# A change to a kernel

A Trainium2 kernel in raw Bass for eight cores. Each change is traced through the code before it is run; then its result is given, and at the end why.

## The reference

~~~python
import math
import jax, jax.numpy as jnp
from jax import lax
import numpy as np
D_MODEL = 1024
BATCH = 8
SEQ = 2048
DEPTH = 4
DEC_BATCH = 128
DEC_SEQ = 8
PAST_LEN = 16384
PAGE_SIZE = 128
N_MIXERS = 2
POOL_WINDOWS = (2, 4, 8, 16)
POOL_GROUPS = len(POOL_WINDOWS)
POOL_GW = D_MODEL // POOL_GROUPS
POOL_MAXW = max(POOL_WINDOWS)
POOL_BUF = POOL_MAXW - 1
GLA_HEADS = 4
GLA_DK = D_MODEL // 2
GLA_DV = D_MODEL
GLA_DKH = GLA_DK // GLA_HEADS
GLA_DVH = GLA_DV // GLA_HEADS
GLA_GATE_RANK = 16
GLA_GATE_TEMP = 16.0
GLA_CHUNK = 32
GLA_IN = 2 * GLA_DK + 2 * GLA_DV + GLA_GATE_RANK
D_FF = ((8 * D_MODEL + 3 * 256 - 1) // (3 * 256)) * 256
N_POOL_LAYERS = (DEPTH + 1) // 2
N_GLA_LAYERS = DEPTH // 2
EPS = 1e-6
kernel_name = "pool_gla_hybrid_decoder_step"
def rmsnorm(x, g):
    xf = x.astype(jnp.float32)
    y = xf * lax.rsqrt(jnp.mean(xf * xf, axis=-1, keepdims=True) + EPS)
    return y.astype(x.dtype) * g
def swiglu(h, w1, w3, w2):
    return (jax.nn.silu(h @ w1) * (h @ w3)) @ w2
def pool_mixer(u, ctx, pos, w_pool, scale):
    B, T, D = u.shape
    ext = jnp.concatenate([jnp.zeros((B, 1, D), u.dtype), ctx.astype(u.dtype), u], axis=1)
    cs = jnp.cumsum(ext.astype(jnp.float32), axis=1)
    lag = jnp.concatenate(
        [cs[:, POOL_MAXW - w:POOL_MAXW - w + T, g * POOL_GW:(g + 1) * POOL_GW]
         for g, w in enumerate(POOL_WINDOWS)], axis=-1)
    sums = (cs[:, POOL_MAXW:] - lag).reshape(B, T, POOL_GROUPS, POOL_GW)
    wins = jnp.array(POOL_WINDOWS, dtype=jnp.int32)
    counts = jnp.minimum(pos[:, None] + 1, wins[None, :]).astype(jnp.float32)
    pooled = sums / counts[None, :, :, None]
    diff = (pooled - u.astype(jnp.float32).reshape(B, T, POOL_GROUPS, POOL_GW)).astype(u.dtype)
    y = jnp.einsum('btgc,gcd->btgd', diff, w_pool).reshape(B, T, D) * scale
    new_ctx = ext[:, -POOL_BUF:]
    return y, new_ctx
def gla_recurrence(q, k, v, log_a, S0):
    B, T, H, _ = q.shape
    C = min(GLA_CHUNK, T)
    n = -(-T // C)
    pad = n * C - T
    def prep(t):
        t = jnp.pad(t.astype(jnp.float32), ((0, 0), (0, pad), (0, 0), (0, 0)))
        return t.reshape(B, n, C, H, t.shape[-1]).transpose(1, 0, 3, 2, 4)
    qs, ks, vs, gs = prep(q), prep(k), prep(v), prep(log_a)
    mask = jnp.tril(jnp.ones((C, C), dtype=bool))[:, :, None]
    def step(S, inp):
        qc, kc, vc, gc = inp
        b = jnp.cumsum(gc, axis=2)
        diff = b[:, :, :, None, :] - b[:, :, None, :, :]
        decay = jnp.exp(jnp.where(mask, diff, -jnp.inf))
        A = jnp.einsum('bhid,bhjd,bhijd->bhij', qc, kc, decay)
        o = jnp.einsum('bhij,bhjv->bhiv', A, vc) + jnp.einsum('bhid,bhdv->bhiv', qc * jnp.exp(b), S)
        b_last = b[:, :, -1:, :]
        S_new = jnp.exp(b_last[:, :, 0, :, None]) * S + jnp.einsum('bhjd,bhjv->bhdv', kc * jnp.exp(b_last - b), vc)
        return S_new, o
    S_fin, os_ = lax.scan(step, S0.astype(jnp.float32), (qs, ks, vs, gs))
    o = os_.transpose(1, 0, 3, 2, 4).reshape(B, n * C, H, -1)[:, :T]
    return o, S_fin
def gla_mixer(u, S0, w_in, w_a2, b_a, norm_w, w_o):
    B, T, _ = u.shape
    proj = u @ w_in
    q = proj[..., :GLA_DK].reshape(B, T, GLA_HEADS, GLA_DKH) * (GLA_DKH ** -0.5)
    k = proj[..., GLA_DK:2 * GLA_DK].reshape(B, T, GLA_HEADS, GLA_DKH)
    v = proj[..., 2 * GLA_DK:2 * GLA_DK + GLA_DV].reshape(B, T, GLA_HEADS, GLA_DVH)
    r = proj[..., 2 * GLA_DK + GLA_DV:2 * GLA_DK + 2 * GLA_DV]
    a_low = proj[..., 2 * GLA_DK + 2 * GLA_DV:]
    log_a = (jax.nn.log_sigmoid((a_low @ w_a2 + b_a).astype(jnp.float32)) / GLA_GATE_TEMP)
    log_a = log_a.reshape(B, T, GLA_HEADS, GLA_DKH)
    o, S = gla_recurrence(q, k, v, log_a, S0)
    o = o * lax.rsqrt(jnp.mean(o * o, axis=-1, keepdims=True) + EPS)
    o = o.astype(u.dtype) * norm_w.reshape(GLA_HEADS, GLA_DVH)
    o = o.reshape(B, T, GLA_DV) * jax.nn.silu(r)
    return o @ w_o, S.astype(S0.dtype)
def trunk(x, pool_ctx, gla_S, pos, norm_mix, norm_ffn, norm_final, pool_w, pool_scale,
          gla_w_in, gla_w_a2, gla_b_a, gla_norm, gla_w_o, ffn_w1, ffn_w3, ffn_w2):
    new_pool, new_gla = [], []
    for i in range(DEPTH):
        h = rmsnorm(x, norm_mix[i])
        j = i // N_MIXERS
        if i % N_MIXERS == 0:
            y, c = pool_mixer(h, pool_ctx[j], pos, pool_w[j], pool_scale[j])
            new_pool.append(c)
        else:
            y, S = gla_mixer(h, gla_S[j], gla_w_in[j], gla_w_a2[j], gla_b_a[j], gla_norm[j], gla_w_o[j])
            new_gla.append(S)
        x = x + y
        x = x + swiglu(rmsnorm(x, norm_ffn[i]), ffn_w1[i], ffn_w3[i], ffn_w2[i])
    return rmsnorm(x, norm_final), jnp.stack(new_pool), jnp.stack(new_gla)
def setup_inputs(seed: int = 0) -> dict:
    key = jax.random.key(seed)
    ks = jax.random.split(key, 20)
    f32 = jnp.float32
    nrm = lambda k, shape, s: jax.random.normal(k, shape, f32) * s
    return {
        "x_prompt": nrm(ks[0], (BATCH, SEQ, D_MODEL), 1.0),
        "x_sample": nrm(ks[1], (DEC_BATCH, DEC_SEQ, D_MODEL), 1.0),
        "state_pool": nrm(ks[2], (N_POOL_LAYERS, DEC_BATCH, POOL_BUF, D_MODEL), 1.0),
        "state_gla": nrm(ks[3], (N_GLA_LAYERS, DEC_BATCH, GLA_HEADS, GLA_DKH, GLA_DVH), 0.3),
        "norm_mix": 1.0 + nrm(ks[4], (DEPTH, D_MODEL), 0.02),
        "norm_ffn": 1.0 + nrm(ks[5], (DEPTH, D_MODEL), 0.02),
        "norm_final": 1.0 + nrm(ks[6], (D_MODEL,), 0.02),
        "pool_w": nrm(ks[7], (N_POOL_LAYERS, POOL_GROUPS, POOL_GW, POOL_GW), POOL_GW ** -0.5),
        "pool_scale": 1.0 + nrm(ks[8], (N_POOL_LAYERS, D_MODEL), 0.1),
        "gla_w_in": nrm(ks[9], (N_GLA_LAYERS, D_MODEL, GLA_IN), D_MODEL ** -0.5),
        "gla_w_a2": nrm(ks[10], (N_GLA_LAYERS, GLA_GATE_RANK, GLA_DK), GLA_GATE_RANK ** -0.5),
        "gla_b_a": nrm(ks[11], (N_GLA_LAYERS, GLA_DK), 0.1),
        "gla_norm": 1.0 + nrm(ks[12], (N_GLA_LAYERS, GLA_DV), 0.02),
        "gla_w_o": nrm(ks[13], (N_GLA_LAYERS, GLA_DV, D_MODEL), GLA_DV ** -0.5),
        "ffn_w1": nrm(ks[14], (DEPTH, D_MODEL, D_FF), D_MODEL ** -0.5),
        "ffn_w3": nrm(ks[15], (DEPTH, D_MODEL, D_FF), D_MODEL ** -0.5),
        "ffn_w2": nrm(ks[16], (DEPTH, D_FF, D_MODEL), D_FF ** -0.5),
    }
def reference(x_prompt, x_sample, state_pool, state_gla, norm_mix, norm_ffn, norm_final, pool_w, pool_scale,
              gla_w_in, gla_w_a2, gla_b_a, gla_norm, gla_w_o, ffn_w1, ffn_w3, ffn_w2):
    B, T = x_prompt.shape[0], x_prompt.shape[1]
    Bs, Ts = x_sample.shape[0], x_sample.shape[1]
    pos_prompt = jnp.arange(T, dtype=jnp.int32)
    pos_sample = PAST_LEN + jnp.arange(Ts, dtype=jnp.int32)
    pool0 = jnp.zeros((N_POOL_LAYERS, B, POOL_BUF, D_MODEL), x_prompt.dtype)
    gla0 = jnp.zeros((N_GLA_LAYERS, B, GLA_HEADS, GLA_DKH, GLA_DVH), jnp.float32)
    y_prompt, new_pool_prompt, new_gla_prompt = trunk(
        x_prompt, pool0, gla0, pos_prompt, norm_mix, norm_ffn, norm_final, pool_w, pool_scale,
        gla_w_in, gla_w_a2, gla_b_a, gla_norm, gla_w_o, ffn_w1, ffn_w3, ffn_w2)
    y_sample, new_pool_sample, new_gla_sample = trunk(
        x_sample, state_pool, state_gla, pos_sample, norm_mix, norm_ffn, norm_final, pool_w, pool_scale,
        gla_w_in, gla_w_a2, gla_b_a, gla_norm, gla_w_o, ffn_w1, ffn_w3, ffn_w2)
    return (y_prompt, y_sample, new_pool_prompt, new_gla_prompt, new_pool_sample, new_gla_sample)
~~~

## The kernel

This version passes the check below. Parts that the changes do not touch are left out, as marked.

~~~python
import contextlib
import collections
import numpy as np
import concourse.bass as bass
import concourse.mybir as mybir
from concourse.bass_utils import run_bass_kernel_spmd
F32 = mybir.dt.float32
BF16 = mybir.dt.bfloat16
AF = mybir.ActivationFunctionType
ALU = mybir.AluOpType
D = 1024
NC8 = 8
NCH = 8
# ... lines 14 to 16 left out
NT = SEQ + NSS * TS
# ... lines 18 to 21 left out
STS = [(0, 512), (512, 512), (1024, 512), (1536, 512), (2048, 128)]
SAMPLE = 4
# ... lines 24 to 27 left out
V_MIX = 0
# ... lines 29 to 33 left out
C_ID = 0
# ... lines 35 to 37 left out
C_IC = 400
NCONST = 460
# ... lines 40 to 42 left out
class Prog:
# ... lines 44 to 51 left out
        self.at = {e: 0.0 for e in self.ENGS}
# ... lines 53 to 57 left out
    def regions(ap):
# ... lines 59 to 77 left out
        if inner_s != 1 or nouter > 64:
            hi = f0 + sum((c - 1) * abs(s) for s, c in free) + 1
# ... lines 80 to 86 left out
        return ap.tensor.name.startswith("ps")
# ... lines 88 to 95 left out
        for lo, hi in ranges:
# ... lines 97 to 113 left out
    def add(self, eng, fn, reads=(), writes=(), is_dma=False, extra=(), took=0.3):
# ... lines 115 to 203 left out
    def finalize(self, nc, stack):
# ... lines 205 to 242 left out
        for ins in allins:
# ... lines 244 to 259 left out
            for k, (sem, val, d) in need_d.items():
# ... lines 261 to 263 left out
                ins.waits.append((sem, val))
# ... lines 265 to 268 left out
            for d in sorted(need_e.values(), key=lambda x: -x.uid):
                if known[d.eng] >= d.semval:
                    continue
                ins.waits.append((self.esem[d.eng], d.semval))
# ... lines 273 to 301 left out
class Step:
    __slots__ = ("fn", "need", "give", "urgent", "lane", "seq", "cells")
    def __init__(self, fn, need=(), give=(), urgent=False, lane=0):
        self.fn = fn
        self.urgent = urgent
        self.need = tuple(need)
        self.give = tuple(give)
        self.lane = lane
        self.seq = None
        self.cells = None
# ... lines 312 to 322 left out
class Ring:
# ... lines 324 to 334 left out
    def pump(self, most=None):
# ... lines 336 to 338 left out
        while most != 0 and self.free and self.todo:
            s = self.free.popleft()
            key, load = self.todo.popleft()
            self.held[key] = (s, load(s))
            most = most - 1 if most is not None else None
    def view(self, key):
        if self.still and key not in self.held:
            load = [f for k, f in self.todo if k == key][0]
# ... lines 347 to 351 left out
    def done(self, key):
        if self.still:
            return
        s, _ = self.held.pop(key)
# ... lines 356 to 360 left out
        for _ in range(k):
# ... lines 362 to 371 left out
def merge(P, banks, rings, counts, main, groups, slack, behind):
# ... lines 373 to 408 left out
    while True:
# ... lines 410 to 423 left out
        if heads:
# ... lines 425 to 429 left out
            if pick is None:
# ... lines 431 to 435 left out
                if cand:
                    t, _, s = min(cand)
# ... lines 438 to 446 left out
def build_program():
# ... lines 448 to 474 left out
    with stack:
        def sb(name, shape, dt):
            return stack.enter_context(nc.sbuf_tensor(name, list(shape), dt))
        xT = sb("xT", [128, NCH, NT], F32)
        hT = sb("hT", [128, NCH, NT], BF16)
# ... lines 480 to 485 left out
        cst = sb("cst", [128, NCONST], F32)
        smk = sb("smk", [128, NSCAN], BF16)
        idb = sb("idb", [128, 128], BF16)
# ... lines 489 to 498 left out
        class Area:
            def __init__(self, at):
                self.at = at
            def take(self, nbytes):
                r = self.at
                self.at += (nbytes + 127) // 128 * 128
                assert self.at <= ARENA_BYTES, self.at
                return r
            def f(self, n):
                o = self.take(4 * n)
                return arena[:, o // 4: o // 4 + n]
            def b(self, n):
                o = self.take(2 * n)
                return arena_b[:, o // 2: o // 2 + n]
# ... lines 513 to 519 left out
        def mm(out, lhsT, rhs, start=True, stop=True):
            k = many(rhs) * (4 if rhs.dtype == F32 else 1)
            return P.add("pe", lambda e: e.matmul(out, lhsT, rhs, start=start, stop=stop),
                         reads=[lhsT, rhs], writes=[out], took=max(k, 128) / 2400.0 + 0.003)
# ... lines 524 to 539 left out
        def tt(eng, out, in0, in1, op):
            return P.add(eng, lambda e: e.tensor_tensor(out, in0, in1, op), reads=[in0, in1], writes=[out],
                         took=dve_us(many(out)))
# ... lines 543 to 546 left out
        def stt(out, in0, scalar, in1, op0, op1):
            reads = [in0, in1] + ([] if isinstance(scalar, (int, float)) else [scalar])
            return P.add("dve", lambda e: e.scalar_tensor_tensor(out, in0, scalar, in1, op0, op1),
                         reads=reads, writes=[out], took=dve_us(many(out)) + 0.03)
        def scan(out, data0, data1, initial, op0, op1):
            reads = [data0, data1] + ([] if isinstance(initial, (int, float)) else [initial])
            return P.add("dve", lambda e: e.tensor_tensor_scan(out, data0, data1, initial, op0, op1),
                         reads=reads, writes=[out], took=dve_us(2 * many(out)))
        def cp(eng, out, in_):
            if eng == "act":
                return act(out, in_, AF.Copy)
            return P.add(eng, lambda e: e.tensor_copy(out, in_), reads=[in_], writes=[out], took=dve_us(many(out)))
        def memset(eng, out, val):
            return P.add(eng, lambda e: e.memset(out, val), writes=[out], took=dve_us(many(out)))
# ... lines 561 to 566 left out
        def vcol(base, idx):
            return vecs[:, base + idx: base + idx + 1]
# ... lines 569 to 572 left out
        ident = cst[:, C_ID:C_ID + 128]
# ... lines 574 to 586 left out
        def plan_ffn(p, l):
# ... lines 588 to 591 left out
            def rows(c0, g, m):
                def load(s):
                    v = s[:, 0:g * 256].rearrange("p (k n) -> p k n", k=g)
                    dma("pool", v, w2[l][c0 * 128:(c0 + g) * 128, m * 128:(m + 2) * 128]
                        .rearrange("(k p) n -> p k n", p=128))
                    return v
                return load
            def wide(c0, i):
                def load(s):
                    v = s.rearrange("p (k n) -> p k n", k=2)
                    dma("pool", v, w2[l][(c0 + 2 * i) * 128:(c0 + 2 * i + 2) * 128, :]
                        .rearrange("(k p) n -> p k n", p=128))
                    return v
# ... lines 605 to 615 left out
        def plan_gla(p, j):
            wi = w_in[j].rearrange("(k p) n -> p k n", p=128)
            def qk(h):
                def load(s):
                    v = s.rearrange("p (a k n) -> p a k n", a=2, k=8)
                    for a in range(2):
                        dma("pool", v[:, a], wi[:, :, a * 512 + h * 128:a * 512 + (h + 1) * 128])
                    return v
                return load
            def vr(h, base):
                def load(s):
                    v = s.rearrange("p (k n) -> p k n", k=8)
                    dma("pool", v, wi[:, :, base + h * 256:base + (h + 1) * 256])
                    return v
                return load
            def wo(h):
                def load(s):
                    v = s.rearrange("p (k n) -> p k n", k=2)
                    dma("pool", v, w_o[j][h * 256:(h + 1) * 256, :].rearrange("(k p) n -> p k n", p=128))
                    return v
                return load
# ... lines 637 to 641 left out
        def plan_pool(j):
            def load(s):
                v = s.rearrange("p (g k n) -> p g k n", g=4, k=2)
                dma("pool", v, pool_w[j].rearrange("g (k p) n -> p g k n", p=128))
                return v
            gring.plan(("pw", j), load)
        rsn = Count()
        counts = [rsn]
        def norm_stat_steps(t, got, need=(), lane=0):
            t0, n = STS[t]
            def sq(c):
                act(hT[:, c:c + 2, t0:t0 + n], xT[:, c:c + 2, t0:t0 + n], AF.Square, scale=1.0 / 32.0)
            def ones(cs):
                for c in cs:
                    mm(got["b"][:, 0:n], onesb[:, :], hT[:, c, t0:t0 + n], start=(c == 0), stop=(c == NCH - 1))
            def s2():
                got["b"] = banks.get()
                ones(range(0, 4))
            def s3():
                ones(range(4, 8))
                rs = rstd[rsn.next() % 2 if lane == 0 else lane % 2]
                act(rs[:, 0:n], got["b"][:, 0:n], AF.Ln, bias=EPS)
                act(rs[:, 0:n], rs[:, 0:n], AF.Exp, scale=-0.5)
                banks.put(got["b"])
                got["rs"] = rs
            return [Step(lambda c=c: sq(c), [("xm",) + k[1:] + (c + 1,) for k in need], lane=lane) for c in (0, 2, 4, 6)] + [
                Step(s2, lane=lane), Step(s3, lane=lane)]
        def weave(body, tail):
            at = len(body) - 4
            out = body[:at + 2]
            for i in range(2):
                out += [tail[i], body[at + 2 + i]]
            return out + tail[2:]
        def norm_steps(t, gbase, need=(), give=(), lane=0):
            t0, n = STS[t]
            got = {"rs": rstd[0]}
            def apply(cs):
                for c in cs:
                    stt(hT[:, c, t0:t0 + n], xT[:, c, t0:t0 + n], vcol(gbase, c), got["rs"][:, 0:n],
                        ALU.mult, ALU.mult)
            return norm_stat_steps(t, got, need, lane) + [
                Step(lambda: apply(range(0, 4)), urgent=True, lane=lane),
                Step(lambda: apply(range(4, 8)), give=give, urgent=True, lane=lane)]
        def ffn_steps(p, l, half, tanh):
            tiles = HALVES[half]
            steps = []
            nth = Count()
            counts.append(nth)
            def ab(bi, c0, pr, jj, t, last):
                t0, n = STS[t]
                j = 2 * pr + jj
                cs = slice(jj * 128, (jj + 1) * 128)
                st = {}
                def s1():
                    W1 = fring.view((p, bi, "w1", pr))
                    a = st["a"] = banks.get()
                    for k in range(NCH):
                        mm(a[:, 0:n], W1[:, k, cs], hT[:, k, t0:t0 + n], start=(k == 0), stop=(k == NCH - 1))
                    th = st["th"] = fth[nth.next() % 2]
                    if tanh:
                        act(th[:, 0:n], a[:, 0:n], AF.Tanh, scale=0.5)
                    else:
                        act(th[:, 0:n], a[:, 0:n], AF.Silu)
                        banks.put(a)
                    if last:
                        fring.done((p, bi, "w1", pr))
                def s2():
                    W3 = fring.view((p, bi, "w3", pr))
                    b = banks.get()
                    th = st["th"]
                    if tanh:
                        stt(th[:, 0:n], th[:, 0:n], 1.0, st["a"][:, 0:n], ALU.add, ALU.mult)
                        banks.put(st["a"])
                    for k in range(NCH):
                        mm(b[:, 0:n], W3[:, k, cs], hT[:, k, t0:t0 + n], start=(k == 0), stop=(k == NCH - 1))
                    tt("dve", gb[:, j, HCOL[t]:HCOL[t] + n], th[:, 0:n], b[:, 0:n], ALU.mult)
                    banks.put(b)
                    if last:
                        fring.done((p, bi, "w3", pr))
                need = [("fn", l, t)] if bi == 0 and j == 0 else []
                return [Step(s1, need), Step(s2)]
            def yy(bi, g, m, t, last, give):
                t0, n = STS[t]
                wide = p == 8 and bi == 3
                def s():
                    py = banks.get()
                    ms = slice((m % 2) * 128, (m % 2 + 1) * 128)
                    for j in range(g):
# ... lines 730 to 733 left out
                        mm(py[:, 0:n], wt, gb[:, j, HCOL[t]:HCOL[t] + n], start=(j == 0), stop=(j == g - 1))
                    x = xT[:, m, t0:t0 + n]
                    if tanh:
                        stt(x, py[:, 0:n], 0.5, x, ALU.mult, ALU.add)
                    else:
                        tt("dve", x, py[:, 0:n], x, ALU.add)
                    banks.put(py)
                    if last and wide:
                        if m == NCH - 1:
# ... lines 743 to 746 left out
                return Step(s, give=give)
            blocks = blocks_of(p)
            for bi, (c0, g) in enumerate(blocks):
                final = bi == len(blocks) - 1
                abs_ = {(pr, t): [x for jj in range(2) for x in ab(bi, c0, pr, jj, t, t == tiles[-1] and jj == 1)]
                        for pr in range(g // 2) for t in tiles}
                ys = {(m, t): yy(bi, g, m, t, t == tiles[-1] and (m % 2 == 1),
                                 ([("xm", l, t, m)] + [("x", l, t)] * (m == NCH - 1)) if final else ())
                      for m in range(NCH) for t in tiles}
                if p == 8 and final:
                    for t in tiles:
                        for pr in range(g // 2):
                            steps += abs_[pr, t]
                        steps += [ys[m, t] for m in range(NCH)]
                    continue
                if p == 1 and bi == 0:
                    for t in (0, 1):
                        for pr in range(g // 2):
                            steps += abs_[pr, t]
                        steps += [ys[m, t] for m in range(NCH)]
                    for pr in range(g // 2):
                        steps += abs_[pr, SAMPLE]
                    steps += [ys[m, SAMPLE] for m in range(NCH)]
                    continue
                if bi == 0:
                    order = [(pr, t) for t in tiles for pr in range(g // 2)]
                else:
                    order = [(pr, t) for pr in range(g // 2) for t in tiles]
                for o_ in order:
                    steps += abs_[o_]
                if final:
                    steps += [ys[m, t] for t in tiles for m in range(NCH)]
                else:
# ... lines 780 to 839 stand in the diff
            def grp(g):
                def s():
                    PW = gring.view(("pw", j))
                    for m in range(2):
                        pb = banks.get()
                        for k in range(2):
                            mm(pb[:, 0:n], PW[:, g, k, m * 128:(m + 1) * 128], hT[:, 2 * g + k, t0:t0 + n],
                               start=(k == 0), stop=(k == 1))
                        c = 2 * g + m
                        stt(xT[:, c, t0:t0 + n], pb[:, 0:n], vcol(V_PSC + j * 8, c), xT[:, c, t0:t0 + n],
                            ALU.mult, ALU.add)
                        banks.put(pb)
                return s
            return [Step(grp(g)) for g in range(4)]
        ebn = Count()
        counts.append(ebn)
        def pool_prompt_steps(l, si, need=()):
            j = l // 2
            t0, n = STS[si]
            got = {}
            def chunk(c):
                def s():
# ... lines 862 to 892 stand in the diff
            si = SAMPLE
            t0, n = STS[si]
            got = {}
            ES = ESF[:, 16:384].rearrange("p (b n) -> p b n", b=16)
            SW3 = SWN[:, :].rearrange("p (b n) -> p b n", b=16)
            def s0():
                for part, (r0, nr) in enumerate([(0, 128), (128, 112)]):
                    dma("sp", STG[part][0:nr, :], sp_in[j].rearrange("b r d -> (b r) d")[r0:r0 + nr, :])
                dma("sp", nps[j][:, 0:7, :], sp_in[j][:, 8:15, :])
                memset("dve", ESF[:, 0:16], 0.0)
            def ctx(c):
                def s():
                    pc = banks.get()
                    for part, (r0, nr) in enumerate([(0, 128), (128, 112)]):
                        mm(pc[:, r0:r0 + nr], STG[part][0:nr, c * 128:(c + 1) * 128], ident[0:nr, 0:nr])
                    cp("act", ES[:, :, 0:15], pc[:, 0:240].rearrange("p (b r) -> p b r", b=16))
                    banks.put(pc)
                return s
            def chunk(c):
# ... lines 912 to 919 stand in the diff
                        return
                    scan(SWN[:, :], ESF[:, 16:384], ESF[:, 16 - w:384 - w], 0.0, ALU.add, ALU.subtract)
                    stt(hT[:, c, t0:t0 + n].rearrange("p (b t) -> p b t", b=16), SW3[:, :, 15:23], 1.0 / w,
                        ES[:, :, 15:23], ALU.mult, ALU.subtract)
                return s
            def turn(c):
                def s():
                    if c % 4 == 0:
                        got["u"] = banks.get()
                    mm(got["u"][:, (c % 4) * 128:(c % 4 + 1) * 128], USc[:, :], ident)
                    if c % 4 == 3:
                        got["u%d" % (c // 4)] = got["u"]
                return s
            def outs():
                for half in range(2):
                    cp("act", STG[0][:, half * 512:(half + 1) * 512], got["u%d" % half][:, :])
                    banks.put(got["u%d" % half])
                for b in range(NSS):
                    dma("sp", nps[j][b, 7:15, :], STG[0][b * 8:(b + 1) * 8, :])
            steps = [Step(s0, urgent=True)] + norm_stat_steps(si, got, need)
            for c in range(NCH):
                steps += [Step(ctx(c)), Step(chunk(c), urgent=True), Step(turn(c))]
            return steps + pool_mm_steps(j, si) + [Step(outs)]
        def pool_out(j):
            def outp():
# ... lines 945 to 951 stand in the diff
                gring.done(("pw", j))
            return Step(outp)
        def pool_steps(l, half):
            steps = []
            for t in HALVES[half]:
                need = [("x", l - 1, t)] if l > 0 else []
                ns = norm_steps(t, V_FFN + l * 8, give=[("fn", l, t)])
                if t == SAMPLE:
                    steps += pool_sample_steps(l, need) + ns
                else:
                    steps += weave(pool_prompt_steps(l, t, need), ns)
            if half == 1:
                steps.append(pool_out(l // 2))
            return steps
        GA = Area(0)
        Ust = GA.f(1024).rearrange("p (h n) -> p h n", h=4)
        ec = GA.f(64).rearrange("p (h t n) -> p h t n", h=4, t=4)
        ecs = GA.f(16)
        e1 = GA.f(512)
        Ep = GA.f(512)
        qtb = [GA.b(512) for _ in range(2)]
        kt = GA.b(512)
        khtok = GA.b(512).rearrange("p (t n) -> p t n", t=4)
        At = GA.b(512).rearrange("p (t n) -> p t n", t=4)
        vt = GA.b(1024).rearrange("p (t n) -> p t n", t=4)
        sr = GA.b(1024).rearrange("p (c n) -> p c n", c=2)
        og = GA.b(1024).rearrange("p (c n) -> p c n", c=2)
        rs2 = GA.f(512)
        tmpf_o = [GA.take(2048) for _ in range(2)]
        tmpf = [arena[:, o // 4:o // 4 + 512] for o in tmpf_o]
        Sbf = GA.b(1280).rearrange("p (t n) -> p t n", t=5)
        S0f = [GA.f(512).rearrange("p (b n) -> p b n", b=2) for _ in range(3)]
        S0b = [GA.b(512).rearrange("p (b n) -> p b n", b=2) for _ in range(4)]
# ... lines 985 to 987 left out
        def gla_steps(p, l, half):
            j = l // 2
            tiles = HALVES[half]
# ... lines 991 to 996 left out
            if half == 0:
                steps.append(Step(gate_w, urgent=True, lane=2))
            def alow(t):
                t0, n = STS[t]
                def s():
                    pb = banks.get()
                    for k in range(NCH):
                        mm(pb[0:16, 0:n], WAL[:, k, :], hT[:, k, t0:t0 + n], start=(k == 0), stop=(k == NCH - 1))
                    cp("act", AL[0:16, HCOL[t]:HCOL[t] + n], pb[0:16, 0:n])
                    banks.put(pb)
                return Step(s, lane=2)
            for t in tiles:
                steps += norm_steps(t, V_MIX + l * 8, need=[("x", l - 1, t)], lane=2) + [alow(t)]
            units = [(h, t) for h in range(4) for t in tiles]
            def unit(i):
                h, t = units[i]
                t0, n = STS[t]
                nt = n // 128
                smp = t == SAMPLE
                tg0 = t0 // 128
                first, lastu = t in (0, 2), t == tiles[-1]
                qt = qtb[i % 2]
                mask = cst[:, C_MASK_S:C_MASK_S + 128] if smp else cst[:, C_MASK_P:C_MASK_P + 128]
# ... lines 1020 to 1026 left out
                def g1a():
                    X = B["X"] = banks.get()
                    mm(X[:, 0:n], WA[0:17, h * 128:(h + 1) * 128], AL[0:17, HCOL[t]:HCOL[t] + n])
# ... lines 1030 to 1033 left out
                def g2():
                    scan(e1[:, 0:n], sm, e1[:, 0:n], 0.0, ALU.mult, ALU.add)
                    act(Ep[:, 0:n], e1[:, 0:n], AF.Exp, scale=-1.0 / 16.0)
                    act(e1[:, 0:n], e1[:, 0:n], AF.Exp, scale=1.0 / 16.0)
                    if smp:
                        cp("dve", ecs[:, :], Ep[:, 7:128:8])
                    else:
                        cp("dve", ec[:, h, t, :], Ep[:, 127:512:128])
                def q():
                    b = banks.get()
                    for k in range(NCH):
                        mm(b[:, 0:n], W("qk")[:, 0, k, :], hT[:, k, t0:t0 + n], start=(k == 0), stop=(k == NCH - 1))
                    stt(qt[:, 0:n], b[:, 0:n], scale_q, Ep[:, 0:n], ALU.mult, ALU.mult)
                    banks.put(b)
                def k_():
                    b = banks.get()
                    for k in range(NCH):
                        mm(b[:, 0:n], W("qk")[:, 1, k, :], hT[:, k, t0:t0 + n], start=(k == 0), stop=(k == NCH - 1))
                    tt("dve", kt[:, 0:n], b[:, 0:n], e1[:, 0:n], ALU.mult)
                    banks.put(b)
                    drop("qk")
                def r(c):
                    def s():
                        b = banks.get()
                        for k in range(NCH):
                            mm(b[:, 0:n], W("r")[:, k, c * 128:(c + 1) * 128], hT[:, k, t0:t0 + n],
                               start=(k == 0), stop=(k == NCH - 1))
                        act(tmpf[c][:, 0:n], b[:, 0:n], AF.Tanh, scale=0.5)
                        stt(sr[:, c, 0:n], tmpf[c][:, 0:n], 1.0, b[:, 0:n], ALU.add, ALU.mult)
# ... lines 1063 to 1066 left out
                def v(half_):
                    def s():
                        ts_ = [x for x in (2 * half_, 2 * half_ + 1) if x < nt]
                        if ts_:
                            b = banks.get()
                            for i_, x in enumerate(ts_):
                                for k in range(NCH):
                                    mm(b[:, i_ * 256:(i_ + 1) * 256], hT[:, k, t0 + x * 128:t0 + (x + 1) * 128],
                                       W("v")[:, k, :], start=(k == 0), stop=(k == NCH - 1))
                            nn = len(ts_)
                            cp("act", vt[:, ts_[0]:ts_[0] + nn, :], b[:, 0:nn * 256].rearrange("p (t n) -> p t n", t=nn))
# ... lines 1078 to 1081 left out
                def a():
                    b = banks.get()
                    for x in range(nt):
                        sl = slice(x * 128, (x + 1) * 128)
                        mm(b[:, sl], kt[:, sl], qt[:, sl])
                    tt("dve", At[:, 0:nt, :], b[:, 0:n].rearrange("p (t n) -> p t n", t=nt),
                       mask.unsqueeze(1).broadcast_to([128, nt, 128]), ALU.mult)
                    banks.put(b)
                def tr():
                    b = banks.get()
                    for x in range(nt):
                        sl = slice(x * 128, (x + 1) * 128)
                        mm(b[:, sl], kt[:, sl], idb[:, :])
                    if smp:
                        cp("act", khs[:, :], b[:, 0:n])
                    else:
                        cp("act", khtok[:, 0:nt, :], b[:, 0:n].rearrange("p (t n) -> p t n", t=nt))
# ... lines 1099 to 1158 left out
                    def f():
                        for e in es:
                            for i_ in range(2):
                                b_ = 2 * e + i_
                                for c in range(2):
                                    mm(B["O"][c][:, b_ * 8:b_ * 8 + 8], S0b[e % 4][:, i_, c * 128:(c + 1) * 128],
                                       qt[:, b_ * 8:b_ * 8 + 8], start=False, stop=(b_ == NSS - 1))
                            if e < 4:
                                s0b_load(e + 4)
                        if es[-1] == 7:
                            osq()
                    return f
                def eighth(e):
                    def f():
                        Sf = S0f[e % 3]
                        q_ = e // 2
                        Db = banks.get()
                        mm(Db[:, :], khs[32 * q_:32 * q_ + 32, :], vm[32 * q_:32 * q_ + 32, (e % 2) * 2:(e % 2) * 2 + 2, :])
                        tt("dve", Sf, Sf, Db[:, :].rearrange("p (b n) -> p b n", b=2), ALU.add)
                        banks.put(Db)
                        for i_ in range(2):
                            b_ = 2 * e + i_
                            act(Sf[:, i_, :], Sf[:, i_, :], AF.Copy, scale=ecs[:, b_:b_ + 1])
                        dma("sp", ngs[j][2 * e:2 * e + 2, h].rearrange("b d v -> d b v"), Sf)
                        if e + 3 < 8:
                            s0f_load(e + 3)
# ... lines 1185 to 1199 left out
                def w(ms):
                    def s():
                        for m in ms:
                            py = banks.get()
                            for c in range(2):
                                mm(py[:, 0:n], W("o")[:, c, m * 128:(m + 1) * 128], og[:, c, 0:n],
                                   start=(c == 0), stop=(c == 1))
                            tt("dve", xT[:, m, t0:t0 + n], py[:, 0:n], xT[:, m, t0:t0 + n], ALU.add)
# ... lines 1208 to 1216 left out
            def st(*fns, urgent=False, lane=0):
# ... lines 1218 to 1221 left out
                if fs:
                    steps.append(Step(run, urgent=urgent, lane=lane))
            PR, BA, SS = 4, 3, 5
            st(U[0]["g1a"], U[0]["g1b"], lane=PR)
            st(U[0]["g2"], urgent=True, lane=PR)
            for i in range(len(U) + 1):
# ... lines 1228 to 1232 left out
                st(Bu.get("s"), urgent=True, lane=PR)
                if A and A["smp"]:
                    st(A["s0"], urgent=True, lane=BA)
# ... lines 1236 to 1248 left out
                st(Bu.get("g"), urgent=True, lane=BA)
# ... lines 1250 to 1258 left out
                if Bu and Bu["h"] == 3:
                    ns = norm_steps(Bu["t"], V_FFN + l * 8, give=[("fn", l, Bu["t"])], lane=BA)
                    steps.append(ns[0])
# ... lines 1262 to 1266 left out
                st(N.get("g2"), urgent=True, lane=PR)
# ... lines 1268 to 1271 left out
        FA = Area(0)
        ystg = [FA.f(1024) for _ in range(6)]
        dg = FA.f(1024).rearrange("p (c n) -> p c n", c=8)
        rst = [FA.f(32) for _ in range(2)]
        def final_steps(half):
            steps = []
            def gains():
                for c in range(NCH):
                    ts1("dve", dg[:, c, :], ident, vcol(V_FIN, c), ALU.mult)
            if half == 0:
                steps.append(Step(gains))
            def tile(t):
                t0, n = STS[t]
                nt = n // 128
                rs = rst[t % 2]
                got = {}
                def sq(c):
                    act(hT[:, c:c + 2, t0:t0 + n], xT[:, c:c + 2, t0:t0 + n], AF.Square, scale=1.0 / 32.0)
                def stat():
                    b = banks.get()
                    for x in range(nt):
                        for c in range(NCH):
                            mm(b[:, x * 8:x * 8 + 8], hT[:, c, t0 + x * 128:t0 + (x + 1) * 128], onesb[:, 0:8],
                               start=(c == 0), stop=(c == NCH - 1))
                    act(rs[:, 0:nt * 8], b[:, 0:nt * 8], AF.Ln, bias=EPS)
                    act(rs[:, 0:nt * 8], rs[:, 0:nt * 8], AF.Exp, scale=-0.5)
                    banks.put(b)
                def turn(i):
                    x, hf = i // 2, i % 2
                    def s():
                        pb = got[i] = banks.get()
                        for cc in range(4):
                            c = hf * 4 + cc
                            mm(pb[:, cc * 128:(cc + 1) * 128], xT[:, c, t0 + x * 128:t0 + (x + 1) * 128], dg[:, c, :])
                    return s
                def out(i):
                    x, hf = i // 2, i % 2
                    tg = t0 // 128 + x
                    def s():
                        st = ystg[tg % 6]
                        o_ = st[:, hf * 512:(hf + 1) * 512]
                        if hf == 0:
                            act(o_, got[i][:, :], AF.Copy, scale=rs[:, x * 8:x * 8 + 1])
                        else:
                            ts1("dve", o_, got[i][:, :], rs[:, x * 8:x * 8 + 1], ALU.mult)
                            dma("sp", y_out[tg * 128:(tg + 1) * 128, :], st)
                        banks.put(got[i])
                    return s
                early = 6 if t == 3 else 0
                for c in (0, 2, 4, 6):
                    steps.append(Step(lambda c=c: sq(c), [("xm", 3, t, c + 1)]))
                steps.extend(Step(turn(i)) for i in range(early))
                steps.append(Step(stat))
                for i in range(2 * nt):
                    if i >= early:
                        steps.append(Step(turn(i)))
                    steps.append(Step(out(i)))
                    if i == early - 1:
                        steps.extend(Step(turn(k)) for k in range(early, 2 * nt))
                        early = 2 * nt
            for t in HALVES[half]:
                tile(t)
            return steps
        plan_pool(0)
        plan_gla(2, 0)
        plan_gla(3, 0)
        plan_pool(1)
        plan_gla(6, 1)
        plan_gla(7, 1)
        for p in range(1, 9):
            plan_ffn(p, (p - 1) // 2)
        gring.pump(1)
        gring.lend(fring, 4)
        def pump_all():
            if not fring.still:
                fring.pump()
                gring.pump()
        main = [[] for _ in range(10)]
        side = [[] for _ in range(10)]
        for p in range(1, 9):
            main[p] = ffn_steps(p, (p - 1) // 2, (p - 1) % 2, p in (2, 3, 6, 7))
        for p in range(0, 8):
            l, half = p // 2, p % 2
# ... lines 1355 to 1361 stand in the diff
                for c in range(NCH):
                    side[p] += p0[6 + c:7 + c] + more[c * per:(c + 1) * per]
                side[p] += [Step(pump_all, urgent=True)] + p0[14:] + p1[6:]
                side[p] += input_steps(SAMPLE) + p2[:1] + p2[1:]
                continue
            side[p] += pool_steps(l, half) if l % 2 == 0 else gla_steps(p, l, half)
        side[8] = final_steps(0)
        side[9] = final_steps(1)
        flat = [x for m in main for x in m]
        groups = [side[0] + side[1], side[2] + side[3], side[4] + side[5], side[6] + side[7], side[8] + side[9]]
        merge(P, banks, [fring, gring], counts, flat, groups, 0.15, BEHIND)
        P.finalize(nc, stack)
        with nc.Block() as block:
            @block.tensor
            def _(e):
                P.emit("pe", e)
            @block.scalar
            def _(e):
                P.emit("act", e)
            @block.vector
            def _(e):
                P.emit("dve", e)
            @block.gpsimd
            def _(e):
                P.emit("pool", e)
            @block.sync
            def _(e):
                P.emit("sp", e, final=True)
    return nc, P
def _make_consts():
# ... lines 1392 to 1400 left out
    for g in range(4):
        w = 2 << g
        t = np.arange(15)
        c[:, C_IC + g * 15:C_IC + (g + 1) * 15] = (1.0 / np.minimum(t + 1, w)).astype(np.float32)[None, :]
# ... lines 1405 to 1410 left out
def _colvec(v):
    v = np.asarray(v, np.float32).reshape(-1, NCH, 128)
    return np.ascontiguousarray(v.transpose(2, 0, 1).reshape(128, -1))
_CACHE = {}
def kernel(x_prompt, x_sample, state_pool, state_gla, norm_mix, norm_ffn, norm_final, pool_w, pool_scale,
# ... lines 1416 to 1420 left out
    nc, _ = _CACHE["nc"]
# ... lines 1422 to 1430 left out
    for c in range(NC8):
# ... lines 1432 to 1436 left out
        in_maps.append(m)
# ... lines 1438 to 1447 left out
~~~

## The check

Each version is built for the chip and then run in the instruction-level simulator with its race detector on. The run must end, and the outputs must be finite and agree with the reference within bounds. A version can fail by a data race, a semaphore race, a deadlock, NaN or inf, wrong values, a read of memory that it has not written, or a refusal by the build. The simulator fills memory that was never written with NaN and refuses most reads of bytes that still belong to an earlier tile.

## Change 1, to the kernel above

~~~diff
--- before.py
+++ after.py
@@ -780,60 +780,38 @@
                     steps += [ys[m, t] for m in range(NCH) for t in tiles]
             return steps
         PA = Area(0)
-        EB = [PA.f(528) for _ in range(4)]
-        WB = [PA.f(512) for _ in range(2)]
-        HAL = PA.f(128).rearrange("p (c n) -> p c n", c=8)
-        WL = PA.f(8)
+        EC = PA.f(8 * 544).rearrange("p (c n) -> p c n", c=8)
+        WB = [PA.f(528) for _ in range(2)]
         T15 = PA.f(15)
         STG = [PA.f(1024) for _ in range(2)]
         ESF = PA.f(384)
         SWN = PA.f(368)
         USc = PA.f(128)
-        IA = Area(PA.at)
-        iobuf = STG
-        ihi = [IA.b(1024) for _ in range(2)]
-        ilo = [IA.b(1024) for _ in range(2)]
         IF = Area(PA.at)
-        iobuf4 = STG + [IF.f(1024) for _ in range(2)]
+        iobuf = STG + [IF.f(1024)]
         def input_steps(si):
             t0, n = STS[si]
             steps = []
-            plain = True
             def one(t):
-                io, hi, lo = iobuf[t % 2], ihi[t % 2], ilo[t % 2]
-                if plain:
-                    io = iobuf4[t % 4]
-                def s1():
+                io = iobuf[t % 3]
+                def load():
                     dma("sp", io, xin[t * 128:(t + 1) * 128, :])
-                def conv():
-                    cp("act", hi[:, :], io[:, :])
-                    tt("dve", lo[:, :], io[:, :], hi[:, :], ALU.subtract)
-                def s2():
+                def turn():
                     for half in range(2):
                         pb = banks.get()
                         for cc in range(4):
                             c = half * 4 + cc
-                            if plain:
-                                mm(pb[:, cc * 128:(cc + 1) * 128], io[:, c * 128:(c + 1) * 128], ident)
-                                continue
-                            mm(pb[:, cc * 128:(cc + 1) * 128], hi[:, c * 128:(c + 1) * 128], idb[:, :],
-                               start=True, stop=False)
-                            mm(pb[:, cc * 128:(cc + 1) * 128], lo[:, c * 128:(c + 1) * 128], idb[:, :],
-                               start=False, stop=True)
-                        cp("act" if half == 0 or plain else "dve", xT[:, half * 4:half * 4 + 4, t * 128:(t + 1) * 128],
+                            mm(pb[:, cc * 128:(cc + 1) * 128], io[:, c * 128:(c + 1) * 128], ident)
+                        cp("act", xT[:, half * 4:half * 4 + 4, t * 128:(t + 1) * 128],
                            pb[:, :].rearrange("p (c n) -> p c n", c=4))
                         banks.put(pb)
-                return s1, s2, conv
+                return Step(load, urgent=True), Step(turn)
             pairs = [one(t) for t in range(t0 // 128, (t0 + n) // 128)]
-            ahead = 3 if plain else 2
-            for pr in pairs[:ahead]:
-                steps.append(Step(pr[0], urgent=True))
-            for i, (_, s2, conv) in enumerate(pairs):
-                if not plain:
-                    steps.append(Step(conv))
-                if i + ahead < len(pairs):
-                    steps.append(Step(pairs[i + ahead][0], urgent=True))
-                steps.append(Step(s2))
+            steps += [p[0] for p in pairs[:2]]
+            for i, (_, turn) in enumerate(pairs):
+                if i + 2 < len(pairs):
+                    steps.append(pairs[i + 2][0])
+                steps.append(turn)
             return steps
         def pool_mm_steps(j, t):
             t0, n = STS[t]
@@ -862,31 +840,28 @@
                     w = 2 << (c // 2)
                     rs = got["rs"]
                     en = ebn.next()
-                    Eb = EB[en % 4]
+                    Eb = EC[:, c, :]
                     Wb = WB[en % 2]
-                    if si == 0:
-                        memset("pool", Eb[:, 0:16], 0.0)
-                    else:
-                        cp("pool", Eb[:, 0:16], HAL[:, c, :])
-                    stt(Eb[:, 16:16 + n], xT[:, c, t0:t0 + n], vcol(V_MIX + l * 8, c), rs[:, 0:n],
+                    lo = 33 - w
+                    stt(Eb[:, 32:32 + n], xT[:, c, t0:t0 + n], vcol(V_MIX + l * 8, c), rs[:, 0:n],
                         ALU.mult, ALU.mult)
-                    cp("pool", HAL[:, c, :], Eb[:, n:n + 16])
                     if w == 2:
                         if si == 0:
-                            cp("dve", Eb[:, 15:16], Eb[:, 16:17])
-                        tt("dve", hT[:, c, t0:t0 + n], Eb[:, 15:15 + n], Eb[:, 16:16 + n], ALU.subtract)
-                        return
-                    scan(Wb[:, 0:n], Eb[:, 16:16 + n], Eb[:, 16 - w:16 - w + n],
-                         0.0 if si == 0 else WL[:, c:c + 1], ALU.add, ALU.subtract)
+                            cp("dve", Eb[:, 31:32], Eb[:, 32:33])
+                        tt("dve", hT[:, c, t0:t0 + n], Eb[:, 31:31 + n], Eb[:, 32:32 + n], ALU.subtract)
+                    else:
+                        scan(Wb[:, 0:n + w - 1], Eb[:, lo:32 + n], Eb[:, lo - w:32 + n - w], 0.0, ALU.add, ALU.subtract)
+                        stt(hT[:, c, t0:t0 + n], Wb[:, w - 1:w - 1 + n], 1.0 / w, Eb[:, 32:32 + n], ALU.mult, ALU.subtract)
+                    if si == 0 and w > 2:
+                        g = c // 2
+                        tt("dve", T15[:, :], Wb[:, w - 1:w + 14], cst[:, C_IC + g * 15:C_IC + (g + 1) * 15], ALU.mult)
+                        tt("dve", hT[:, c, 0:15], T15[:, :], Eb[:, 32:47], ALU.subtract)
                     if si < 3:
-                        cp("pool", WL[:, c:c + 1], Wb[:, n - 1:n])
-                    stt(hT[:, c, t0:t0 + n], Wb[:, 0:n], 1.0 / w, Eb[:, 16:16 + n], ALU.mult, ALU.subtract)
-                    if si == 0:
-                        g = c // 2
-                        tt("dve", T15[:, :], Wb[:, 0:15], cst[:, C_IC + g * 15:C_IC + (g + 1) * 15], ALU.mult)
-                        tt("dve", hT[:, c, 0:15], T15[:, :], Eb[:, 16:31], ALU.subtract)
+                        cp("pool", Eb[:, 16:32], Eb[:, n + 16:n + 32])
                 return s
-            return (norm_stat_steps(si, got, need) + [Step(chunk(c), urgent=True) for c in range(NCH)]
+            def clean():
+                memset("dve", EC[:, :, 0:32], 0.0)
+            return ([Step(clean)] * (si == 0) + norm_stat_steps(si, got, need) + [Step(chunk(c), urgent=True) for c in range(NCH)]
                     + pool_mm_steps(j, si))
         def pool_sample_steps(l, need=()):
             j = l // 2
@@ -912,8 +887,9 @@
                 def s():
                     w = 2 << (c // 2)
                     rs = got["rs"]
-                    stt(USc[:, :], xT[:, c, t0:t0 + n], vcol(V_MIX + l * 8, c), rs[:, 0:n], ALU.mult, ALU.mult)
-                    cp("pool", ES[:, :, 15:23], USc[:, :].rearrange("p (b t) -> p b t", b=16))
+                    stt(ES[:, :, 15:23], xT[:, c, t0:t0 + n].rearrange("p (b t) -> p b t", b=16), vcol(V_MIX + l * 8, c),
+                        rs[:, 0:n].rearrange("p (b t) -> p b t", b=16), ALU.mult, ALU.mult)
+                    cp("act", USc[:, :].rearrange("p (b t) -> p b t", b=16), ES[:, :, 15:23])
                     if w == 2:
                         tt("dve", hT[:, c, t0:t0 + n].rearrange("p (b t) -> p b t", b=16), ES[:, :, 14:22],
                            ES[:, :, 15:23], ALU.subtract)
@@ -945,7 +921,7 @@
                 for half in range(2):
                     pb = banks.get()
                     for cc in range(4):
-                        mm(pb[0:15, cc * 128:(cc + 1) * 128], HAL[:, half * 4 + cc, 1:16], ident)
+                        mm(pb[0:15, cc * 128:(cc + 1) * 128], EC[:, half * 4 + cc, 529:544], ident)
                     cp("act", STG[1][0:15, half * 512:(half + 1) * 512], pb[0:15, :])
                     banks.put(pb)
                 dma("sp", npp[j], STG[1][0:15, :])
@@ -1355,7 +1331,8 @@
             if p == 0:
                 ps = pool_steps(0, 0)
                 each = 6 + NCH + 4 + 8
-                p0, p1, p2 = ps[:each], ps[each:2 * each], ps[2 * each:]
+                p0, p1, p2 = ps[1:each + 1], ps[each + 1:2 * each + 1], ps[2 * each + 1:]
+                side[p].append(ps[0])
                 side[p] += input_steps(0) + p0[:6] + input_steps(1) + p1[:6]
                 more = [s for si in (2, 3) for s in input_steps(si)]
                 per = (len(more) + 7) // 8
~~~

### Trace

1. The hunks, in order.
- Arena layout: `EB`, `HAL`, `WL` give way to `EC` (8 x 544 F32). `WB` becomes 528 wide. `iobuf` has three buffers.
- `input_steps`: the dead `plain == False` path goes. Rotation is `t % 3`, with two loads ahead.
- `pool_prompt_steps`: persistent per-chunk `EC[:, c, :]`, history in columns 0:32, data at 32:544. The scan is longer and always has initial 0.0. A new `clean` step appears.
- `pool_sample_steps`: the stt writes `ES[:, :, 15:23]` directly, and ScalarE copies it to `USc`.
- `pool_out`: reads `EC[..., 529:544]`.
- Side list for p == 0: slices shift by one, and `ps[0]` goes first.

2. Space. `EC` takes 17408 bytes and `WB` 2 x 2176, giving 21760. `T15` 128, `STG` 8192, `ESF` 1536, `SWN` 1536 and `USc` 512 bring it to 33664. `IF` adds 4096, so the top is 37760. The printed part of `GA`, under the same `ARENA_BYTES` assert, is:
- 4096+256+128+2048+2048 = 8576
- qtb 2048, kt, khtok and At 3072, to 13696
- vt, sr, og 6144, rs2 2048, to 21888
- tmpf 4096, Sbf 2560, to 28544
- S0f 6144, S0b 4096, to 38784

That area passes already, so 37760 fits.

3. Input rotation. For tiles 0..3 the order is load 0, load 1, load 2, turn 0, load 3, turn 1, turn 2, turn 3. Load 2 uses buffer 2 while tiles 0 and 1 hold buffers 0 and 1. Load 3 reuses buffer 0 and is added after turn 0 read it. `dma` and `mm` go through the recorder with their operands, so the write-after-read has a recorded pair. Sample tile 16 uses buffer 1 (`STG[1]`), and its turn precedes `s0`, which reloads `STG`. Each call still yields 8 steps for four tiles, so `more` has 16 and `per` is 2, as before.

4. Side slicing. `each` is 6 + 8 + 4 + 8 = 26. With `[Step(clean)] * (si == 0)`, the tile-0 body has 19 steps and the woven list 27. `weave` cuts at `len(body) - 4`, which counts from the end, so the extra head does no harm. `ps[0]` is `clean`, `ps[1:27]` is tile 0, `ps[27:53]` is tile 1, and the rest is the sample. `p0[6]` is still the first chunk. No step is lost or repeated.

5. Who writes the history before its first read? `memset("dve", EC[:, :, 0:32], 0.0)` covers columns 0..31 of all eight chunks. The stt writes 32..543. The lowest scan read is `lo - w` = 33 - 32 = 1 for w = 16. For w = 2, column 31 is read, and it is cleaned or replaced. Nothing unwritten is read. For l = 2, `clean` runs again at the head of that group; whether the arena's previous user has finished depends on `merge`, whose lines are left out.

6. Scan shapes for w = 16, n = 512. `lo` = 17. `data0` is 17:544, 527 elements. `data1` is 1:528, also 527. Output is `Wb[:, 0:527]` in a 528-wide buffer. For w = 4: `lo` = 29, 29:544 and 25:540 are 515 each. Shapes agree and stay inside the chunk.

7. Carry. `cp("pool", Eb[:, 16:32], Eb[:, n + 16:n + 32])` moves 528:544 into 16:32, disjoint ranges, in SBUF, which GpSimd may access. The next tile's reads of 16:32 have a recorded writer. After tile 3 no copy runs, and 529:544 holds the final 15 tokens for `pool_out`, as the old `HAL[..., 1:16]` did, since tile 3's stt wrote 32..543.

8. Does a scan from 0.0 give the window sum? With ops add then subtract, W[k] is the sum of `data0[0..k]` minus the sum of `data1[0..k]`. Take tile 0, w = 4: `data0` starts at 29 and `data1` at 25. At k = 3 the value is E29+E30+E31+E32 minus E25+E26+E27+E28. All of 25..31 are zero after `clean`, so the result is E32, correct. At later k everything cancels to the last four elements. Tile 0 is right, and the `T15` correction for tokens 0..14 reads `Wb[w-1:w+14]`, aligned with it.

9. The same for tile 1, w = 4. Columns 16..31 now hold tokens 496..511. At k = 3, the output for token 512, the added part is E29..E32, tokens 509..512, the wanted window. The subtracted part is E25..E28, tokens 505..508, which were never added, since `data0` starts at 29. Does a later element cancel it? At k = 4 the scan adds E33 and subtracts E29, so the offset stays. At the last output, k = 514, it is window(token 1023) minus tokens 505..508. The offset persists over all 512 columns.

10. Other widths on tile 1. For w = 8, `lo` = 25 and the unmatched elements are E17..E24, eight real tokens. For w = 16, `lo` = 17 and they are E1..E16: 1..15 stay zero, but E16 is token 496, so one real token is subtracted. The w = 2 chunks use no scan and are right. The removed code started from `WL[:, c:c + 1]`, the previous tile's last window sum, which supplied the start state of its own scan. Tiles 2 and 3 repeat the fault with their own history.

11. Size. The entries are normalised, of order 1. For w = 4 the pooled mean is off by a sum of four tokens over 4, about 0.5 in spread. For w = 8 it is about 0.35, and for w = 16 about 0.06. This enters `hT`, passes through `pool_w` with unit gain and is added to `xT` for tokens 512..2047. It is far above bf16 rounding and finite.

12. Sample path. The stt operands are all `[128, 16, 8]` views in SBUF. `cp("act", USc...)` follows and `turn` reads `USc` as before. The next chunk's stt overwrites `ES` 15:23 after ScalarE's read, a recorded pair. The zero initial is right there, since `ESF[:, 0:16]` is zero and rows are contiguous, so every subtracted nonzero element was added earlier.

13. Weighing. Slots, space, slices and operands close on the printed lines. The scan's start state is wrong on every schedule for tiles 1 to 3 in six of eight chunks. The forecast is a run that ends with finite prompt outputs that disagree with the reference.

Verdict before the run: it gives wrong values (chance of passing: 3 in 100).

### Result

The version gave wrong values.

~~~text
output 0 (8, 2048, 1024): relative error 3.646e-01 (under 2e-2 is asked for); farthest at (3, 690, 276): 2.52848219871521 for -0.07392210513353348
output 1 (128, 8, 1024): relative error 6.337e-03 (under 2e-2 is asked for); farthest at (124, 1, 551): -0.10285692662000656 for -0.054701849818229675
output 2 (2, 8, 15, 1024): relative error 2.212e-01 (under 2e-2 is asked for); farthest at (1, 7, 1, 362): -0.7484375238418579 for 1.053627848625183
output 3 (2, 8, 4, 128, 256): relative error 4.969e-01 (under 2e-2 is asked for); farthest at (1, 6, 1, 125, 26): -24.36168098449707 for -5.727422714233398
output 4 (2, 128, 15, 1024): relative error 2.311e-03 (under 2e-2 is asked for); farthest at (1, 4, 7, 327): 1.7834923267364502 for 1.744812250137329
output 5 (2, 128, 4, 128, 256): relative error 6.755e-03 (under 2e-2 is asked for); farthest at (1, 4, 3, 62, 230): 5.00791072845459 for 5.15990686416626
~~~

## Trying a fix

Steps 9 and 10 found this fault: output 0's 3.646e-01, farthest at token 690 of tile 1, is the unmatched subtraction, and outputs 2 and 3 inherit it. A repair can keep `lo - w` to `lo - 1` zero; carrying only `w - 1` tokens does so and keeps the 0.0 start.

~~~diff
--- before.py
+++ after.py
@@ -858,5 +858,5 @@
                         tt("dve", hT[:, c, 0:15], T15[:, :], Eb[:, 32:47], ALU.subtract)
                     if si < 3:
-                        cp("pool", Eb[:, 16:32], Eb[:, n + 16:n + 32])
+                        cp("pool", Eb[:, lo:32], Eb[:, n + lo:n + 32])
                 return s
             def clean():
~~~

Widths 4, 8 and 16 carry 3, 7 and 15 tokens, which the first window needs; the columns below `lo` keep the zeros of `clean`, so every nonzero element subtracted was added before. Width 2 carries column 31 alone, the only one it reads. Shapes and space stay. The remaining risk is a second fault that the first hid, chiefly the place of `clean` in layer 2 against left-out lines of `merge`; the passing outputs do not test it. Chance of passing: 90 in 100.

The patched version passed the check.

The patched version passes, so the shorter carry cures the arithmetic fault, and no second fault shows in the simulator. It was not run on a chip. The pass also covers `clean` in layer 2 as the left-out lines of `merge` place it. The patch adds no order and gives up no part of the change: persistent `EC`, the 0.0 start and the longer scan all stay.

## Why change 1 failed

A running-window scan needs a start state that accounts for every element it subtracts: either an initial value or zeros in front of its first added element. The rule follows from `ALU.add, ALU.subtract` over two shifted views. Before the change, `WL[:, c:c + 1]` carried the last sum on tiles 1 to 3. A chip (not run) would get the same wrong sums, because the operands themselves are wrong.

The trace in hindsight. Steps 8 to 10 decided the case and hold: the zero start is right on tile 0 and wrong on the later prompt tiles. Recounted, the scan lengths of 527 and 515, the arena top of 37760 bytes, the 38784 bytes of the printed part of `GA`, and the 27 woven steps also hold.

Step 5 left open whether `clean` for l = 2 waits for the arena's previous user, because `merge` is left out. The patched version keeps that `clean`, and it passed with the race detector on. The sample outputs, in bounds already in the first run, agree with step 12.

To carry over. When a running-window scan drops its carried initial value for 0.0 and a history prefix, check on the second tile that every element it subtracts was either added earlier in that scan or is zero, for each window width.
